# A change to a kernel

A Trainium2 kernel in raw Bass. Each change is traced through the code before it is run; then its result is given, and at the end why.

## The inputs

From the reference program:

~~~python
D_MODEL = 1024
BATCH = 1
SEQ = 512
DEPTH = 1
DEC_BATCH = 1
DEC_SEQ = 64
PAST_LEN = 1024
CHUNK = 64
Q_BLOCK = 128
FOX_HEADS = D_MODEL // 128
FOX_DH = 64
DIFF_HEADS = D_MODEL // 256
DIFF_DH = 64
FOX_W = FOX_HEADS * FOX_DH
DIFF_W = DIFF_HEADS * 2 * DIFF_DH
MIX_W = FOX_W + DIFF_W
IN_W = 3 * FOX_W + FOX_HEADS + 3 * DIFF_W
REL_BUCKETS = 32
REL_MAX_DIST = 128
PEER_HEADS = 8
PEER_KEYS = 128
PEER_EXPERTS = PEER_KEYS * PEER_KEYS
PEER_QDIM = 256
PEER_TOPK = 16
PEER_BLOCK = 128
LN_EPS = 1e-5
NEG_INF = -1e30
DEEP_ALPHA = (2 * DEPTH) ** 0.25
DEEP_BETA = (8 * DEPTH) ** -0.25
kernel_name = "hybrid_fox_diffattn_peer_stream_step"
_drawn_inputs = setup_inputs
def setup_inputs(seed: int = 0) -> dict:
    key = jax.random.key(seed)
    ks = jax.random.split(key, 32)
    f32 = jnp.float32
    nrm = lambda k, shape, s=1.0: jax.random.normal(k, shape, f32) * s
    col_scale = jnp.concatenate([
        jnp.ones((2 * FOX_W,), f32), jnp.full((FOX_W,), DEEP_BETA, f32),
        jnp.ones((FOX_HEADS + 2 * DIFF_W,), f32), jnp.full((DIFF_W,), DEEP_BETA, f32)])
    return {
        "x_prompt": nrm(ks[0], (BATCH, SEQ, D_MODEL)),
        "x_sample": nrm(ks[1], (DEC_BATCH, DEC_SEQ, D_MODEL)),
        "cache_fox_k": nrm(ks[2], (DEPTH, DEC_BATCH, PAST_LEN, FOX_HEADS, FOX_DH)),
        "cache_fox_v": nrm(ks[3], (DEPTH, DEC_BATCH, PAST_LEN, FOX_HEADS, FOX_DH), DEEP_BETA),
        "cache_fox_logf": jax.nn.log_sigmoid(jax.random.uniform(ks[4], (DEPTH, DEC_BATCH, PAST_LEN, FOX_HEADS), f32, 1.0, 5.0)),
        "cache_diff_k": nrm(ks[5], (DEPTH, DEC_BATCH, PAST_LEN, DIFF_HEADS, 2 * DIFF_DH)),
        "cache_diff_v": nrm(ks[6], (DEPTH, DEC_BATCH, PAST_LEN, DIFF_HEADS, 2 * DIFF_DH), DEEP_BETA),
        "w_in": nrm(ks[7], (DEPTH, D_MODEL, IN_W), D_MODEL ** -0.5) * col_scale,
        "b_f": jax.random.uniform(ks[8], (DEPTH, FOX_HEADS), f32, 1.0, 4.0),
        "lam_q1": nrm(ks[9], (DEPTH, DIFF_DH), 0.1),
        "lam_k1": nrm(ks[10], (DEPTH, DIFF_DH), 0.1),
        "lam_q2": nrm(ks[11], (DEPTH, DIFF_DH), 0.1),
        "lam_k2": nrm(ks[12], (DEPTH, DIFF_DH), 0.1),
        "subln_g": 1.0 + nrm(ks[13], (DEPTH, 2 * DIFF_DH), 0.02),
        "w_out": nrm(ks[14], (DEPTH, MIX_W, D_MODEL), MIX_W ** -0.5 * DEEP_BETA),
        "rel_bias": nrm(ks[15], (REL_BUCKETS, DIFF_HEADS), 0.5),
        "ln1_g": 1.0 + nrm(ks[16], (DEPTH, D_MODEL), 0.02),
        "ln1_b": nrm(ks[17], (DEPTH, D_MODEL), 0.02),
        "ln2_g": 1.0 + nrm(ks[18], (DEPTH, D_MODEL), 0.02),
        "ln2_b": nrm(ks[19], (DEPTH, D_MODEL), 0.02),
        "peer_wq": nrm(ks[20], (DEPTH, D_MODEL, PEER_HEADS * PEER_QDIM), D_MODEL ** -0.5),
        "peer_subkeys": nrm(ks[21], (DEPTH, PEER_HEADS, 2, PEER_KEYS, PEER_QDIM // 2), (PEER_QDIM // 2) ** -0.5),
        "peer_u": nrm(ks[22], (DEPTH, PEER_EXPERTS, D_MODEL), D_MODEL ** -0.5),
        "peer_v": nrm(ks[23], (DEPTH, PEER_EXPERTS, D_MODEL), DEEP_BETA),
    }
def setup_inputs(seed=0):
    import zlib
    import numpy as np
    out = dict(_drawn_inputs(seed))
    spreads = {}
    factors = {'cache_fox_logf': 12.473,
     'lam_q1': 3.017,
     'lam_k1': 4.803,
     'subln_g': 2.709,
     'ln2_g': 8.337,
     'ln2_b': 8.215,
     'cache_fox_k': 2.668}
    for name, (base, spread) in spreads.items():
        noise = np.random.default_rng([zlib.crc32(name.encode()), seed]).standard_normal(out[name].shape)
        drawn = base * np.exp(spread * noise) if base else spread * noise
        out[name] = __import__('jax').numpy.asarray(drawn.astype(out[name].dtype))
    for name, factor in factors.items():
        out[name] = (out[name] * factor).astype(out[name].dtype)
    return out
~~~

## The kernel

This version passes the check below. Parts that the changes do not touch are left out, as marked.

~~~python
from contextlib import ExitStack
import math
import numpy as np
import concourse.bass as bass
from concourse import mybir
ALU = mybir.AluOpType
ACT = mybir.ActivationFunctionType
AX = mybir.AxisListType
F32 = mybir.dt.float32
U32 = mybir.dt.uint32
P = 128
D = 1024
KT = D // P
SEQ, DEC, PAST = 512, 64, 1024
NBP = SEQ // P
NB = NBP + 1
FOX_HEADS, DH = 8, 64
GROUPS = 8
MATS = 2 * GROUPS
SKEYS = PAST + P
QSCALE = DH ** -0.5
MASKED = -1e30 / QSCALE
HEADS, NKEYS, TOPK = 8, 128, 16
HALVES = 2 * HEADS
CAND = TOPK * TOPK
SLOTS = HEADS * TOPK
NEG_MAX = -3.0e38
EPS = 1e-5
ALPHA = 2.0 ** 0.25
LAM_INIT = 0.8 - 0.6 * math.exp(-0.3 * 0)
BUCKETS, MAX_DIST = 32, 128
REACH = PAST + P
FLEN = REACH + SEQ
TPL = 2 * SEQ - P
PROMPT_PART = (REACH - (SEQ - P) - (P - 1), TPL + P - 1, P)
SAMPLE_PART = (P - (DEC - 1), PAST + DEC + DEC - 1, DEC)
SETUP_ROWS = 4
FCH = FLEN // SETUP_ROWS
SMP = NBP
LAST = NB - 1
WRING = 5
HELD = 4
X_STEPS, O_STEPS, W_STEPS = 13, 14, HEADS + 2
H_STEPS, O0_STEPS = 6, 9
def parts_of(p):
    return ((0, 1), (1, 3), (3, 8)) if p == 0 else ((0, 4), (4, 8)) if p == SMP else ((0, 8),)
def t_plan(p):
    plan, ends = [], {h1 - 1: n for n, (_, h1) in enumerate(parts_of(p))}
    rounds = [(r if r < HEADS else None, r - 1 if r else None) for r in range(HEADS + 1)]
    if p == 0:
        rounds = [(0, None), (None, 0), (1, None)] + rounds[2:]
    for r in rounds:
        plan += [("round", r, s) for s in range(4)]
        if r[1] in ends:
            plan += [("decode", ends[r[1]], s) for s in range(5)]
    return plan
def t0_marks():
    out = []
    for steps, lo, hi in ((4, -27.3, -27.0), (4, -26.9, -26.5), (5, -25.2, -24.8), (4, -24.5, -22.0), (4, -21.0, 2.0),
                          (4, 4.0, 7.0), (5, 7.0, 10.0), (25, 10.0, 38.0)):
        out += [lo + (k + 0.5) * (hi - lo) / steps for k in range(steps)]
    return out
PART_BASE = [sum(len(parts_of(q)) for q in range(p)) for p in range(NB + 1)]
def part_at(p, at):
    if p == SMP:
        return PART_BASE[NB]
    return PART_BASE[p] + 1 + next(n for n, (_, h1) in enumerate(parts_of(p)) if at < h1 * TOPK)
PART_STARTS = {(p, h0 * TOPK if p < SMP else 0) for p in range(NB) for h0, _ in parts_of(p)}
URING, VRING = 6, 6
U_MORE, V_MORE = ((368, 1), (438, 2)), ((360, 3), (430, 3))
D_MORE = ((432, 8),)
GRP = 4
MARKS = 16
DRING = 8
JSLOTS = NBP * SLOTS + DEC
U_LAG, H_LAG = 3, 2
D_LAG = U_LAG + H_LAG + GRP - 1
V_LAG = D_LAG + 3
V_AT = V_LAG - U_LAG
J_STEPS = JSLOTS + V_LAG
def part_of(k):
    return min(k // SLOTS, NBP)
def on_tensor(k):
    p = part_of(k)
    at = k - p * SLOTS
    if p == SMP:
        return True
    if at < 3:
        return False
    if 350 <= k < 380:
        return k % 2 == 0
    lo, hi = (52, 116) if p == SMP - 1 else (62, 122)
    return lo <= at < hi or k % 3 != 2
X_PSUM = 440
PE_COUNT = [0]
for _k in range(JSLOTS):
    PE_COUNT.append(PE_COUNT[-1] + on_tensor(_k))
def ring_plan(count, first, more):
    order, had, last, plan, n = list(range(first)), {}, {}, [], first
    more = dict(more)
    for k in range(count):
        if k in more:
            order = list(range(n, n + more[k])) + order
            n += more[k]
        b = order.pop(0)
        order.append(b)
        plan.append((b, last.get(b), had.get(b, 0)))
        last[b], had[b] = k, had.get(b, 0) + 1
    return plan
U_PLAN = ring_plan(JSLOTS, URING, U_MORE)
V_PLAN = ring_plan(JSLOTS, VRING, V_MORE)
D_PLAN = ring_plan(PE_COUNT[JSLOTS], DRING, [(PE_COUNT[k], n) for k, n in D_MORE])
U_BUFS, V_BUFS = (first + sum(n for _, n in more) for first, more in ((URING, U_MORE), (VRING, V_MORE)))
def nkeys(p):
    return PAST + DEC if p == SMP else (p + 1) * P
def rounds_of(p):
    t = -(-nkeys(p) // P)
    return [(c, min(4, t - c)) for c in range(0, t, 4)]
def mats(p):
    return GROUPS if p == SMP else MATS
def a_steps(p):
    return 3 * (GROUPS - 1) + 10 if p == SMP else MATS + 5
def a_end(p):
    return MATS * p + mats(p)
BAND = 32
BIAS_ROW = SEQ + P - 1
T_ROUNDS = [mats(p) * len(rounds_of(p)) for p in range(NB)]
BLOCK_1 = (5, 26), (26, 54), (54, 65), (65, 81), (70, 122)
BLOCKS = (-30, 6), (6, 46), (46, 60), (60, 78), (66, 121)
def mid_slots(p):
    x, a = (BLOCK_1 if p == 1 else BLOCKS)[0:2]
    return range((p - 1) * SLOTS + x[1], (p - 1) * SLOTS + a[1] - 4)
MID_OF = {k: p for p in range(1, SMP) for k in mid_slots(p)}
T_BASE = [sum(T_ROUNDS[:p]) for p in range(NB + 1)]
def spans():
    out = [("j", 0, J_STEPS, 0.0, float(J_STEPS))]
    for p in range(NB):
        if p == 0:
            x, a, o, w, t = (-100.0, -72.0), (-79.2, -45.0), (-45.0, -30.0), (-30.0, -20.0), (-27.3, 40.0)
            out.append(("h", 0, H_STEPS, -58.5, -46.0))
        elif p == SMP:
            x, a, o, w, t = (335.0, 361.0), (361.0, 403.0), (403.0, 417.0), (417.0, 433.0), (422.0, 488.0)
        else:
            x, a, o, w, t = ((p - 1) * SLOTS + np.array(BLOCK_1 if p == 1 else BLOCKS)).astype(float)
            out.append(("c", p, 1, x[1], x[1] + 1.0))
        out += [("x", p, X_STEPS) + tuple(x), ("a", p, a_steps(p)) + tuple(a), ("o", p, O_STEPS if p else O0_STEPS) + tuple(o),
                ("w", p, W_STEPS) + tuple(w), ("t", p, len(t_plan(p))) + tuple(t)]
        end = float(min((p + 1) * SLOTS, JSLOTS) + V_LAG)
        late = 4.0 if p == SMP - 1 else 0.0
        out.append(("f", p, 1, end + 1.0 + late, end + 2.0 + late))
        rows = 433.0 if p == SMP - 2 else end + 4.0 + late if p > SMP - 2 else (p + 1) * SLOTS + 78.0
        out.append(("n", p, 2, rows, rows + (3.0 if p in (1, SMP) else 10.0)))
    out.append(("c", 0, 2, 434.0, 446.0))
    return out
def weave(lanes):
    marks = []
    for name, p, steps, lo, hi in spans():
        marks += [(m, name, p) for m in (t0_marks() if (name, p) == ("t", 0) else
                                         [lo + (k + 0.5) * (hi - lo) / steps for k in range(steps)])]
    live = {}
    for _, name, p in sorted(marks):
        if name in lanes:
            if (name, p) not in live:
                live[name, p] = lanes[name](p)
            next(live[name, p])
    for lane in live.values():
        assert next(lane, None) is None
EARLY = 14
EARLY_AT = {("wo", 4): 6, ("wo", 5): 1, ("wo", 6): 1, ("wo", 7): 1, ("wq", 0): 1, ("wq", 1): 1, ("wq", 2): 1, ("wq", 3): 1, ("wq", 4): 1}
def x_tiles(p):
    return [("qk", i) for i in range(EARLY if p == 1 else 0, MATS)] + [("wv", i) for i in range(HELD, 8)]
def y_tiles(p):
    att = []
    if p == SMP:
        for g in range(GROUPS):
            att += [("ck", g), ("cv", g)]
    return att + [("wo", i) for i in range(KT)] + [("wq", i) for i in range(HALVES)]
STREAM = [(p,) + t for p in range(NB) for t in x_tiles(p) + y_tiles(p)]
WHERE = {t: n for n, t in enumerate(STREAM)}
def build(nc, a, o, scr):
    with ExitStack() as ctx:
        def sb(name, shape, dt=F32):
            return ctx.enter_context(nc.sbuf_tensor(name, shape, dt))
        def sem(name):
            return ctx.enter_context(nc.semaphore(name))
# ... lines 186 to 213 left out
        NK = PAST + DEC
        logit_s = [kv[:, n * NK:(n + 1) * NK] for n in range(2)]
        pT_s = [kv[:, 2 * NK + n * SKEYS:2 * NK + (n + 1) * SKEYS].rearrange("p (c q) -> p c q", q=P) for n in range(2)]
        late = 2 * NK + 2 * SKEYS
# ... lines 218 to 273 left out
        acc = ctx.enter_context(nc.psum_tensor("acc", [P, D], F32))
        mixer = ctx.enter_context(nc.psum_tensor("mixer", [P, 6 * 512], F32))
# ... lines 276 to 376 left out
        def wait(eng, semaphore, value):
            if value > 0:
                eng.wait_ge(semaphore, value)
        class Chain:
            def __init__(self, eng, semaphore):
                self.eng, self.sem, self.n = eng, semaphore, 0
            def link(self, ins):
                self.n += 1
                ins.then_inc(self.sem, 1)
                self.eng.wait_ge(self.sem, self.n)
        def slot(p, kind, i):
            return wring[:, WHERE[(p, kind, i)] % WRING, :]
        def landed(pe, p, kind, i):
            if p == 1 and kind == "qk" and i < EARLY:
                pe.wait_ge(early_in[i], 16)
                return early[i]
            n = WHERE[(p, kind, i)]
            pe.wait_ge(w_in[n % WRING], 16 * (n // WRING + 1))
            return wring[:, n % WRING, :]
        def on_scalar(m):
            return m < FOX_HEADS or m % 2 == 0
        def head_out(eng, p, m):
            if p == SMP:
                eng.wait_ge(oA_out, 12 * SMP + m + 1)
            elif on_scalar(m):
                eng.wait_ge(oA_out, 12 * p + (m + 1 if m < FOX_HEADS else FOX_HEADS + (m - FOX_HEADS) // 2 + 1))
            else:
                eng.wait_ge(oD_out, 4 * p + (m - FOX_HEADS) // 2 + 1)
        def row_added(eng, k):
            if on_tensor(k):
                eng.wait_ge(vP_used, PE_COUNT[k + 1])
            else:
                eng.wait_ge(vD_used, k + 1 - PE_COUNT[k + 1])
        def keys_gone(eng):
            eng.wait_ge(o_done, MATS * SMP)
            eng.wait_ge(out_k, 16 * SMP)
            eng.wait_ge(out_v, 16 * SMP)
        def load(sp, p, kind, i):
            n = WHERE[(p, kind, i)]
            if n >= WRING:
                p0, kind0, i0 = STREAM[n - WRING]
                semaphore, value = {
                    "qk": (qk_done, MATS * p0 + i0 + 1),
                    "wv": (v_done, 8 * p0 + i0 + 1),
                    "ck": (s_done, MATS * p0 + i0 + 1),
                    "cv": (o_done, MATS * p0 + i0 + 1),
# ... lines 423 to 425 left out
                sp.wait_ge(semaphore, value)
            src = {"qk": "w_qk", "wv": "w_v", "wo": "w_out", "wq": "w_pq", "ck": "c_k", "cv": "c_v"}[kind]
            sp.dma_start(wring[:, n % WRING, :], a[src][i]).then_inc(w_in[n % WRING], 16)
        def x_sync(sp, p):
            wait(sp, wo_done, KT * p)
            sp.dma_start(xT[:, :, :].rearrange("p c q -> p (c q)"), a["xT"][p * P:(p + 1) * P, :]).then_inc(xT_in, 16)
            if p == SMP:
                sp.wait_ge(s_done, MATS * SMP)
                sp.dma_start(d_neg[96:96 + FOX_HEADS, 0:PAST], a["c_logf"]).then_inc(lf_in, 16)
            for kind, i in x_tiles(p):
                load(sp, p, kind, i)
                if p == 0 and (kind, i) == ("qk", 0):
                    sp.dma_start(wg[:, :, :].rearrange("p c n -> p (c n)"), a["w_g"]).then_inc(s_const, 16)
                    sp.dma_start(gbias[:, :], a["b_f"]).then_inc(s_const, 16)
                if p == 0 and (kind, i) == ("qk", 2):
                    sp.dma_start(onehot_r, a["onehot"]).then_inc(s_rel, 16)
                    sp.dma_start(relb, a["rel"]).then_inc(s_rel, 16)
                    sp.dma_start(lam_v[:, :, :].rearrange("p c n -> p (c n)"), a["lam"]).then_inc(s_lamin, 16)
                if p >= 3 and (kind, i) == ("qk", 7):
                    y_store(sp, p - 3)
                if p == 0 and (kind, i) in (("qk", 4), ("qk", 6), ("qk", 8), ("qk", 10)):
                    t = i // 2 - 2
                    sp.dma_start(held[:, t, :], a["w_v"][t]).then_inc(held_in, 16)
        def sample_bias(sp, h):
            if h >= 2:
                sp.wait_ge(max_done, MATS * SMP + FOX_HEADS // 2 + h - 1)
            _, n_, copies = SAMPLE_PART
            src = bass.AP(scr["srows"].tensor, h * copies * (n_ + 1) + copies - 1, [[n_, DEC], [1, PAST + DEC]])
            for r in (0, DEC):
                sp.dma_start(bias_s[1 + h % 2][r:r + DEC, 0:PAST + DEC], src).then_inc(sbias_in[h % 2], 16)
        def stores(sp, p):
# ... lines 457 to 469 left out
        def y_sync(sp, p):
# ... lines 471 to 478 left out
            ahead = 0
            for n, (kind, i) in enumerate(y_tiles(p)):
                load(sp, p, kind, i)
                for t in range(ahead, ahead + (EARLY_AT.get((kind, i), 0) if p == 0 else 0)):
                    if t == 2:
                        sp.wait_ge(s_row, SETUP_ROWS)
# ... lines 485 to 487 left out
                    ahead += 1
                if (kind, i) == ("wo", 3):
                    stores(sp, p)
                if (kind, i) in (("cv", 5), ("cv", 6)):
                    sample_bias(sp, i - 3)
        def y_store(sp, p):
            frames = DEC if p == SMP else P
            sp.wait_ge(y_done, p + 1)
            sp.dma_start(o["y"][p * P:p * P + frames, :], y_acc[p % 2][0:frames, :]).then_inc(out_y[p % 2], 16)
        def norm_row(pe, row, banks):
            for hf, bank in enumerate(banks):
                last = pe.matmul(bank, ident[64:96, 64 + row:65 + row].broadcast_to([32, P]),
                                 d_neg[64:96, hf * 512:(hf + 1) * 512], start=True, stop=True)
            return last
        def wide_row(pe, row, hf, bank):
            return pe.matmul(bank, ident[:, 64 + row:65 + row].broadcast_to([P, P]), d_neg[:, hf * 512:(hf + 1) * 512],
                             start=True, stop=True)
        def keep_warm(pe, n):
            for _ in range(n):
                pe.matmul(ps_t[:, :], ident[:, :], d_neg[:, 0:512], start=True, stop=True)
        def bias_rows(pe, rows):
            pe.wait_ge(s_rel, 32)
            for c in rows:
                wait(pe, s_rowc, c - 1)
                pe.matmul(ps_s[0:4, c % 2 * 512:c % 2 * 512 + FCH], relb, onehot_r[:, c * FCH:(c + 1) * FCH], start=True, stop=True)\
                    .then_inc(s_row, 1)
        def x_tensor(pe, p):
            frames = DEC if p == SMP else P
            pe.wait_ge(xT_in, 16 * (p + 1))
            wait(pe, qh_out, HEADS * p)
            wait(pe, t_out, T_BASE[p])
            wait(pe, y_done, p - 2)
# ... lines 520 to 552 left out
        def turned(p, n):
            return ps_o[:, 0, :] if p == SMP and n % 2 else ps_t[:, :]
        def head_sums(p, m, width):
            return ps_o[:, 1 if p else m % 2, 0:width]
        def ready(pe, p):
            pe.wait_ge(q_out, 4 * (p + 1))
            pe.wait_ge(k_out, 2 * (p + 1))
            pe.wait_ge(d_done, p + 1)
            if p == 0:
                pe.wait_ge(s_pad, 1)
                pe.wait_ge(s_made, 6)
                pe.wait_ge(ln_in, 16)
            wait(pe, sc_out, HEADS * p)
        def a_tensor(pe, p):
            nk, tb = nkeys(p), T_BASE[p]
# ... lines 568 to 580 left out
            def transposes(m):
                if not 0 <= m < MATS:
                    return
                pe.wait_ge(exp_done, MATS * p + m + 1)
                wait(pe, t_out, tb + m)
                for j in range(nk // P):
                    last = pe.transpose(turned(p, m)[:, j * P:(j + 1) * P], logit_p[m % 3][:, j * P:(j + 1) * P], ident[:, :])
                last.then_inc(t_done, 1)
# ... lines 589 to 663 left out
        def h_tensor(pe, _):
            pe.wait_ge(oA_out, FOX_HEADS)
            for c in range(4):
                last = pe.transpose(ps_s[:, D + c * P:D + (c + 1) * P], x1[0][:, c * P:(c + 1) * P], ident[:, :])
            last.then_inc(mixF_done, 1)
            yield
            yield
            pe.wait_ge(mixF_out, 1)
            for c in range(4):
                wo_tile(pe, 0, c, mixT0, acc_p)
                yield
        def wo_tile(pe, p, c, mix, sums):
            w = landed(pe, p, "wo", c)
            for hf in range(2):
                last = pe.matmul(sums[hf], mix[:, c, :], w[:, hf * 512:(hf + 1) * 512], start=c == 0, stop=c == KT - 1)
            last.then_inc(wo_done, 1)
            if c == 0:
                for k in range(KT):
                    pe.matmul(sums[k // 4][:, k % 4 * P:(k % 4 + 1) * P], xT[:, k, :], ident_a[:, :], start=False, stop=False)
# ... lines 683 to 722 left out
        def o_tensor(pe, p):
# ... lines 724 to 728 left out
            for c in range(KT):
                last = pe.transpose(ps_s[:, c * P:c * P + frames], x1[p % 3][0:frames, c * P:(c + 1) * P], ident[0:frames, 0:frames])
            last.then_inc(mixT_done, 1)
            yield
            yield
            head_out(pe, p, mats(p) - 2)
            head_out(pe, p, mats(p) - 1)
            if p < SMP:
                pe.wait_ge(u_used, mid_slots(p).stop)
            pe.wait_ge(mixT_out, p + 1)
            for c in range(KT):
                wo_tile(pe, p, c, mixT, [ps_o[:, hf, :] for hf in range(2)])
                if c == 3:
                    yield
            norm_row(pe, 0, [ps_s[:, 0:512], ps_s[:, 512:D]]).then_inc(ln1_row, 1)
            for _ in range(4):
                yield
            pe.wait_ge(attn_read, p)
            norm_row(pe, 1, [ps_o[:, hf, :] for hf in range(2)]).then_inc(ln1_row, 1)
            yield
            yield
            pe.wait_ge(x1_done, p + 1)
            for c in range(KT):
                last = pe.transpose(ps_s[:, c * P:(c + 1) * P], x1[p % 3][:, c * P:(c + 1) * P], ident[:, :])
            last.then_inc(x1T_done, 1)
            yield
            yield
        def w_tensor(pe, p):
            def key_scores(h):
                pe.wait_ge(qh_out, HEADS * p + h + 1)
                if h >= 2:
                    pe.wait_ge(sc_out, HEADS * p + h - 1)
                for j in range(2):
                    last = pe.matmul(ps_s[:, h % 2 * 512 + j * P:h % 2 * 512 + (j + 1) * P], qh[h % 2][:, j * P:(j + 1) * P],
                                     sub_k[:, 2 * h + j, :], start=True, stop=True)
                last.then_inc(sc_done, 1)
            if p == 0:
                pe.wait_ge(s_subk, 16)
            pe.wait_ge(x1T_out, p + 1)
            for t in range(W_STEPS):
                if t < HEADS:
                    if t >= 2:
                        pe.wait_ge(qh_out, HEADS * p + t - 1)
                    for j in range(2):
                        if (p, t, j) == (0, 1, 1):
# ... lines 774 to 778 left out
                        last.then_inc(qh_done, 1)
                if 0 <= t - 1 < HEADS and (p, t) != (0, 1):
                    key_scores(t - 1)
                yield
        def j_tensor(pe, _):
            for j in range(J_STEPS):
                v = j - V_LAG
                if v >= 0 and on_tensor(v):
                    p, n = part_of(v), PE_COUNT[v]
                    first = n == PE_COUNT[p * SLOTS]
                    last_one = PE_COUNT[v + 1] == PE_COUNT[min((p + 1) * SLOTS, JSLOTS)]
                    sums = acc_s if p == SMP else acc_p
                    if first and p == SMP:
                        pe.wait_ge(y_done, SMP - 1)
                    elif first:
# ... lines 794 to 802 left out
        def n_tensor(pe, p):
            pe.wait_ge(sc_out, HEADS * min(p + 3, NB))
            pe.wait_ge(t_out, T_BASE[min(p + 3, NB)])
            wait(pe, y_done, p)
            if p >= SMP - 1:
                pe.wait_ge(u_used, SMP * SLOTS)
                pe.wait_ge(acc_read, SMP)
                norm_row(pe, 2, [ps_o[:, hf, :] for hf in range(2)])
# ... lines 811 to 845 left out
        def mixed_free(act, p):
            if p >= 3:
                act.wait_ge(u_used, (p - 2) * SLOTS)
                act.wait_ge(acc_made, p - 2)
        def a_scalar(act, p):
            nk, tb = nkeys(p), T_BASE[p]
            mixed = x1[p % 3]
            def exps(m):
                if not 0 <= m < MATS:
                    return
                act.wait_ge(max_done, MATS * p + m + 1)
                rows = logit_p[m % 3][:, 0:nk]
                nc.scalar.activation(rows, rows, ACT.Exp, scale=-1.0, bias=neg_max[:, m:m + 1], accum_out=row_sum[:, m:m + 1])\
                    .then_inc(exp_done, 1)
            def move_pT(m):
                if not 0 <= m < MATS:
                    return
                if m >= 2:
                    act.wait_ge(o_done, MATS * p + m - 1)
                act.wait_ge(t_done, tb + m + 1)
                nc.scalar.copy(pT2[m % 2][:, 0:nk // P, :], turned(p, m)[:, 0:nk].rearrange("p (c q) -> p c q", q=P)).then_inc(t_out, 1)
            def output(m):
                if not (0 <= m < MATS and on_scalar(m)):
                    return
                if m == 0:
                    mixed_free(act, p)
                width = DH if m < FOX_HEADS else P
                col = m * DH if m < FOX_HEADS else m // 2 * P
                act.wait_ge(inv_done, MATS * p + m + 1)
                act.wait_ge(o_done, MATS * p + m + 1)
                nc.scalar.activation(mixed[:, col:col + width], head_sums(p, m, width), ACT.Copy,
                                     scale=row_inv[:, m:m + 1]).then_inc(oA_out, 1)
# ... lines 878 to 882 left out
        def sample_scalar(act, p):
# ... lines 884 to 886 left out
            def exps(g_):
                if not 0 <= g_ < GROUPS:
                    return
                act.wait_ge(max_done, MATS * p + g_ + 1)
                rows = logit_s[g_ % 2][:, 0:nk]
                nc.scalar.activation(rows, rows, ACT.Exp, scale=-1.0, bias=neg_max[:, g_:g_ + 1], accum_out=row_sum[:, g_:g_ + 1])\
                    .then_inc(exp_done, 1)
            def move_pT(g_, r):
                if not 0 <= g_ < GROUPS:
                    return
                c0, n = rounds[r]
                keys = min(P, nk - c0 * P)
                if g_ >= 2 and r == 0:
                    act.wait_ge(o_done, MATS * p + g_ - 1)
                act.wait_ge(t_done, tb + nr * g_ + r + 1)
                nc.scalar.copy(pT_s[g_ % 2][0:keys, c0:c0 + n, :],
                               turned(p, nr * g_ + r)[0:keys, 0:n * P].rearrange("p (c q) -> p c q", q=P)).then_inc(t_out, 1)
            def output(g_):
# ... lines 905 to 912 left out
                first = mixed[0:DEC, g_ * P:g_ * P + width]
                other = mixed[0:DEC, g_ * P + DH:(g_ + 1) * P] if fox else second[:, at:at + P]
                nc.scalar.activation(first, ps_o[0:DEC, 1, 0:width], ACT.Copy, scale=row_inv[0:DEC, g_:g_ + 1])
                nc.scalar.activation(other, ps_o[DEC:P, 1, P - width:P], ACT.Copy, scale=row_inv[DEC:P, g_:g_ + 1]).then_inc(oA_out, 1)
# ... lines 917 to 925 left out
        def h_scalar(act, _):
            for t in range(H_STEPS):
                if t == 1:
                    act.wait_ge(mixF_done, 1)
                    nc.scalar.copy(mixT0[:, 0:4, :], ps_s[:, D:D + 512].rearrange("p (c q) -> p c q", q=P)).then_inc(mixF_out, 1)
                yield
# ... lines 932 to 954 left out
        def o_scalar(act, p):
            frames = DEC if p == SMP else P
            for t in range(O_STEPS):
                if t == 1:
                    act.wait_ge(rms_v, p + 1)
                    nc.scalar.activation(ms4[0:frames, 1, :], ms4[0:frames, 0, :], ACT.Sqrt, scale=1.0 / P, bias=eps[0:frames, 0:1])\
                        .then_inc(rms_r, 1)
                if t == 4:
                    act.wait_ge(mixT_done, p + 1)
                    act.wait_ge(o_done, a_end(p))
                    for q in range(0, P, frames):
                        last = nc.scalar.copy(mixT[:, :, q:q + frames],
                                              ps_s[:, 0:D].rearrange("p (c q) -> p c q", q=P)[:, :, 0:frames])
                    last.then_inc(mixT_out, 1)
                if t == 8:
                    act.wait_ge(ln_v, p + 1)
                    nc.scalar.activation(rstd[:, 0:1], mv[:, 1:2], ACT.Sqrt, bias=eps[:, 0:1]).then_inc(ln_r, 1)
                if t == 13:
                    act.wait_ge(x1T_done, p + 1)
                    act.wait_ge(wo_done, KT * (p + 1))
                    nc.scalar.copy(mixT[:, :, :], ps_s[:, 0:D].rearrange("p (c q) -> p c q", q=P)).then_inc(x1T_out, 1)
                yield
        def w_scalar(act, p):
            def query(h):
                if 0 <= h < HEADS:
                    act.wait_ge(qh_done, HALVES * p + 2 * h + 2)
                    if h >= 2:
                        act.wait_ge(sc_done, HEADS * p + h - 1)
                    nc.scalar.copy(qh[h % 2][:, 0:2 * P], ps_o[:, h % 2, 0:2 * P]).then_inc(qh_out, 1)
            def score(h):
                if 0 <= h < HEADS:
                    act.wait_ge(sc_done, HEADS * p + h + 1)
                    if h == 0:
                        wait(act, pick_done, PART_BASE[p])
                    nc.scalar.copy(sc_flat[:, h * 2 * P:(h + 1) * 2 * P], ps_s[:, h % 2 * 512:h % 2 * 512 + 2 * P]).then_inc(sc_out, 1)
            for t in range(W_STEPS):
                if (p, t) == (0, 2):
                    score(0)
# ... lines 993 to 996 left out
        def t_scalar(act, p):
            for kind, n, s in t_plan(p):
                if (kind, s) == ("decode", 0):
                    act.wait_ge(top_done, PART_BASE[p] + n + 1)
                    h0, h1 = parts_of(p)[n]
                    nc.scalar.activation(g_next[:, h0 * TOPK:h1 * TOPK], best_v[:, h0:h1, :].rearrange("p h k -> p (h k)"),
                                         ACT.Exp).then_inc(gexp_done, 1)
                yield
        def j_scalar(act, _):
            for j in range(J_STEPS):
                k = j - U_LAG - H_LAG
                if 0 <= k < JSLOTS and k % GRP == GRP - 1:
                    s = k - GRP + 1
                    p, c = part_of(k), s % MARKS
                    at = s - p * SLOTS
                    act.wait_ge(u_used, k + 1)
                    if s >= MARKS:
                        act.wait_ge(coef_done, (k - MARKS) // GRP + 1)
                    nc.scalar.activation(act_h[:, c:c + GRP], hid[:, c:c + GRP], ACT.Gelu).then_inc(gelu_done, 1)
                    if (p, at) in PART_STARTS:
                        act.wait_ge(pick_done, part_at(p, at))
                    if s >= MARKS:
                        wait(act, diag_done, PE_COUNT[k - MARKS + 1])
                        wait(act, vD_used, k - MARKS + 1 - PE_COUNT[k - MARKS + 1])
                    act.wait_ge(gelu_done, k // GRP + 1)
                    for i in range(GRP):
                        last = nc.scalar.activation(coef[:, c + i:c + i + 1], act_h[:, c + i:c + i + 1], ACT.Copy,
                                                    scale=g[p % 2][:, at + i:at + i + 1])
                    last.then_inc(coef_done, 1)
                    act.wait_ge(coef_done, k // GRP + 1)
# ... lines 1027 to 1046 left out
        def f_scalar(act, p):
            act.wait_ge(ln2_v, p + 1)
            nc.scalar.activation(rstd2[:, p % 2, 0:1], mv2[:, p % 2, 1:2], ACT.Sqrt, bias=eps[:, 0:1]).then_inc(ln2_r, 1)
            yield
        def c_scalar(act, p):
            if p:
# ... lines 1053 to 1058 left out
                return
            act.wait_ge(qh_out, HEADS * NB)
            act.wait_ge(x1_done, NB)
            for hf in range(2):
                nc.scalar.copy(ps_o[:, hf, :], x1[(SMP - 1) % 3][:, hf * 512:(hf + 1) * 512]).then_inc(x_copied, 1)
            yield
            act.wait_ge(sc_out, HEADS * NB)
            act.wait_ge(y_done, SMP - 1)
            for hf in range(2):
                nc.scalar.copy(ps_s[:, hf * 512:(hf + 1) * 512], x1[SMP % 3][:, hf * 512:(hf + 1) * 512]).then_inc(x_copied, 1)
            yield
        def x_vector(dve, p, chain):
# ... lines 1071 to 1073 left out
            for t in range(X_STEPS):
                if t == 1:
# ... lines 1076 to 1082 left out
                    link(nc.vector.tensor_scalar(na, z, -1.0, None, ALU.mult))
                    nc.vector.tensor_tensor(na, na, z, ALU.min).then_inc(gate_z, 1)
                if t == 3:
                    dve.wait_ge(gate_e, p + 1)
# ... lines 1087 to 1094 left out
                if t == 7:
                    link(nc.vector.tensor_tensor(l, l, t5, ALU.mult))
                    link(nc.vector.tensor_tensor(l, l, na, ALU.add))
                    link(nc.vector.tensor_tensor(l, l, e, ALU.mult))
                    nc.vector.scalar_tensor_tensor(lf_row, z, 0.0, l, ALU.min, ALU.subtract).then_inc(logf_done, 1)
                if t == 9:
                    dve.wait_ge(logf_done, p + 1)
# ... lines 1102 to 1126 left out
        def a_vector(dve, p, chain):
            nk, tb, link = nkeys(p), T_BASE[p], chain.link
            mixed = x1[p % 3]
            def logits(m):
# ... lines 1131 to 1134 left out
                if m == 0:
                    wait(dve, sc_done, HEADS * p)
                    if p == 0:
                        dve.wait_ge(s_tmask, 2)
# ... lines 1139 to 1147 left out
            def inverse(m):
                if not 0 <= m < MATS:
                    return
                dve.wait_ge(exp_done, MATS * p + m + 1)
                last = nc.vector.reciprocal(row_inv[:, m:m + 1], row_sum[:, m:m + 1])
                if not on_scalar(m):
                    link(last)
                    last = nc.vector.tensor_scalar(row_inv[:, m:m + 1], row_inv[:, m:m + 1], lam_s[:, 5:6], None, ALU.mult)
                last.then_inc(inv_done, 1)
            def merge(m):
                if not 0 <= m < MATS or on_scalar(m):
                    return
                dst = mixed[:, m // 2 * P:(m // 2 + 1) * P]
                dve.wait_ge(inv_done, MATS * p + m + 1)
                dve.wait_ge(o_done, MATS * p + m + 1)
                head_out(dve, p, m - 1)
                nc.vector.scalar_tensor_tensor(dst, head_sums(p, m, P), row_inv[:, m:m + 1], dst, ALU.mult, ALU.add)\
                    .then_inc(oD_out, 1)
# ... lines 1166 to 1185 left out
            def inverse(g_):
                if not 0 <= g_ < GROUPS:
                    return
                dve.wait_ge(exp_done, MATS * p + g_ + 1)
                last = nc.vector.reciprocal(row_inv[:, g_:g_ + 1], row_sum[:, g_:g_ + 1])
                if g_ >= FOX_HEADS // 2:
                    link(last)
                    last = nc.vector.tensor_scalar(row_inv[DEC:P, g_:g_ + 1], row_inv[DEC:P, g_:g_ + 1], lam_s[DEC:P, 5:6], None, ALU.mult)
                last.then_inc(inv_done, 1)
# ... lines 1195 to 1240 left out
        def o_vector(dve, p, chain):
# ... lines 1242 to 1244 left out
            for t in range(O_STEPS):
# ... lines 1246 to 1249 left out
                        link(nc.vector.tensor_tensor(df, df, second, ALU.add))
                    else:
                        dve.wait_ge(oD_out, 4 * (p + 1))
                        dve.wait_ge(oA_out, 12 * (p + 1))
                    link(nc.vector.tensor_tensor(y_sq[r, :], df, df, ALU.mult))
                    nc.vector.tensor_reduce(ms4[r, 0, :], y_sq[r, :].rearrange("p (h n) -> p h n", h=4), AX.X, ALU.add).then_inc(rms_v, 1)
                if t == 2:
                    dve.wait_ge(rms_r, p + 1)
                    link(nc.vector.reciprocal(ms4[r, 2, :], ms4[r, 1, :]))
                    d4 = mixed[r, 512:D].rearrange("p (h n) -> p h n", h=4)
                    link(nc.vector.tensor_tensor(d4, d4, ms4[r, 2, :].unsqueeze(2).broadcast_to([frames, 4, P]), ALU.mult))
                    nc.vector.tensor_tensor(d4, d4, subln[r, :].unsqueeze(1).broadcast_to([frames, 4, P]), ALU.mult).then_inc(mix_done, 1)
                if t == 7:
                    dve.wait_ge(wo_done, KT * (p + 1))
                    for hf in range(2):
                        last = nc.vector.bn_stats(stats[:, hf, :], ps_o[:, hf, :])
                    link(last)
                    nc.vector.bn_aggr(mv[:, :], stats[:, :, :].rearrange("p a n -> p (a n)")).then_inc(ln_v, 1)
                if t == 9:
                    dve.wait_ge(ln_r, p + 1)
                    link(nc.vector.reciprocal(rstd[:, 1:2], rstd[:, 0:1]))
                    nc.vector.tensor_scalar(mixed[:, :], ps_o2, mv[:, 0:1], rstd[:, 1:2], ALU.subtract, ALU.mult).then_inc(attn_read, 1)
                    dve.wait_ge(attn_read, p)
                    dve.wait_ge(ln1_row, 2 * p + 1)
                    link(nc.vector.tensor_tensor(mixed[:, :], mixed[:, :], ps_s[:, 0:D], ALU.mult))
                if t == 11:
                    dve.wait_ge(ln1_row, 2 * p + 2)
                    nc.vector.tensor_tensor(mixed[:, :], mixed[:, :], ps_o2, ALU.add).then_inc(x1_done, 1)
                yield
        def t_vector(dve, p, chain):
            link = chain.link
            tv = top_v[:, :, :].rearrange("p (h a) k -> p h a k", a=2)
            ti = top_i[:, :, :].rearrange("p (h a) k -> p h a k", a=2)
            c3 = cand[:, :].rearrange("p (i j) -> p i j", j=TOPK)
            g3 = g_next[:, :].rearrange("p (h k) -> p h k", k=TOPK)
            flat = best_i[:, :, :].rearrange("p h k -> p (h k)")
            def last_eight(h):
                return nc.vector.max_index(best_i[:, h, 8:16], best_v[:, h, 8:16], cand2[:, :])
            def search(heads, s):
                r, h = heads
                halves = (2 * r, 2 * r + 1) if r is not None else ()
                if s == 0:
                    for n in halves:
                        dve.wait_ge(sc_out, HEADS * p + r + 1)
                        last = nc.vector.max(top_v[:, n, 0:8], sc[:, n, :])
                    if h is not None:
                        if h and all(h1 != h for _, h1 in parts_of(p)):
                            last_eight(h - 1)
                        last = nc.vector.tensor_tensor(c3, tv[:, h, 0, :].unsqueeze(2).broadcast_to([P, TOPK, TOPK]),
# ... lines 1299 to 1327 left out
                def same(half):
                    link(nc.vector.tensor_tensor(oh3, pick[:, half, cols].unsqueeze(2).broadcast_to([P, nh * TOPK, TOPK]),
                                                 iota16[:, :].unsqueeze(1).broadcast_to([P, nh * TOPK, TOPK]), ALU.is_equal))
                def number(half):
                    link(nc.vector.tensor_tensor(oh4, oh4, ti[:, h0:h1, half, :].unsqueeze(2).broadcast_to([P, nh, TOPK, TOPK]),
                                                 ALU.mult))
# ... lines 1334 to 1399 left out
        def f_vector(dve, p, chain):
            link, y, n = chain.link, y_acc[p % 2], p % 2
            end = min((p + 1) * SLOTS, JSLOTS)
            dve.wait_ge(vP_used, PE_COUNT[end])
            wait(dve, vD_used, end - PE_COUNT[end])
            if p == SMP:
                dve.wait_ge(acc_made, NB)
# ... lines 1407 to 1418 left out
        def n_vector(dve, p, chain):
            link, y, n = chain.link, y_acc[p % 2], p % 2
            dve.wait_ge(ln2_r, p + 1)
            link(nc.vector.reciprocal(rstd2[:, n, 1:2], rstd2[:, n, 0:1]))
            link(nc.vector.tensor_scalar(y[:, :], y[:, :], mv2[:, n, 0:1], rstd2[:, n, 1:2], ALU.subtract, ALU.mult))
            yield
            dve.wait_ge(ln2_row, p + 1)
            link(nc.vector.tensor_tensor(y[:, :], y[:, :], ps_o2 if p >= SMP - 1 else ps_s[:, 0:D], ALU.mult))
            bs = acc_p if p >= SMP - 1 else acc_s
            link(nc.vector.tensor_tensor(y[:, 0:512], y[:, 0:512], bs[0], ALU.add))
            nc.vector.tensor_tensor(y[:, 512:D], y[:, 512:D], bs[1], ALU.add).then_inc(y_done, 1)
            yield
        def gather(pool, table, k):
# ... lines 1432 to 1434 left out
            if table == "peer_u":
                if (p, at) in PART_STARTS:
                    pool.wait_ge(idx_done, part_at(p, at))
                buf, landed_, own = u_buf[b], u_in[b], b < URING
                if before is not None:
# ... lines 1440 to 1451 left out
            pool.indirect_dma_start(buf, None, a[table],
                                    bass.IndirectOffsetOnAxis(ap=idx[p % 2][:, at:at + 1], axis=0)).then_inc(landed_, 16)
        block = ctx.enter_context(nc.Block())
        @block.sync
# ... lines 1456 to 1504 left out
            def copies(first, n, copies_, name, h, signal):
                dst = bass.AP(scr[name].tensor, h * copies_ * (n + 1), [[n + 1, copies_], [1, n]])
                src = bass.AP(scr["row"].tensor, h * FLEN + first, [[0, copies_], [1, n]])
                pool.dma_start(dst, src).then_inc(signal, 16)
# ... lines 1509 to 1530 left out
        def _(pe):
            weave({"x": lambda p: x_tensor(pe, p), "a": lambda p: sample_tensor(pe, p) if p == SMP else a_tensor(pe, p), "h": lambda p: h_tensor(pe, p), "o": lambda p: o_tensor(pe, p) if p else o0_tensor(pe), "w": lambda p: w_tensor(pe, p), "j": lambda p: j_tensor(pe, p),
                   "n": lambda p: n_tensor(pe, p)})
        @block.scalar
        def _(act):
            for c in range(SETUP_ROWS):
                act.wait_ge(s_row, c + 1)
                nc.scalar.mul(row_stage[:, c * FCH:(c + 1) * FCH], ps_s[0:4, c % 2 * 512:c % 2 * 512 + FCH], 1.0 / QSCALE)\
                    .then_inc(s_rowc, 1)
            act.wait_ge(s_lam, 1)
            act.wait_ge(s_made, 1)
            nc.scalar.activation(lam_s[:, 2:4], lam_s[:, 0:2], ACT.Exp).then_inc(s_lame, 1)
            weave({"x": lambda p: x_scalar(act, p), "a": lambda p: sample_scalar(act, p) if p == SMP else a_scalar(act, p), "h": lambda p: h_scalar(act, p), "o": lambda p: o_scalar(act, p) if p else o0_scalar(act), "w": lambda p: w_scalar(act, p), "t": lambda p: t_scalar(act, p),
                   "j": lambda p: j_scalar(act, p), "f": lambda p: f_scalar(act, p), "c": lambda p: c_scalar(act, p)})
# ... lines 1545 to 1560 left out
            def o_lane(p):
                if p == 0:
                    dve.wait_ge(s_subln, 16)
                    chain.link(nc.vector.tensor_scalar(subln[:, :], subln[:, :], 1.0 - LAM_INIT, None, ALU.mult))
                return o_vector(dve, p, chain) if p else o0_vector(dve, chain)
            weave({"x": lambda p: x_vector(dve, p, chain), "a": lambda p: sample_vector(dve, p, chain) if p == SMP else a_vector(dve, p, chain), "o": o_lane, "t": lambda p: t_vector(dve, p, chain),
                   "j": lambda p: j_vector(dve, p), "f": lambda p: f_vector(dve, p, chain), "n": lambda p: n_vector(dve, p, chain)})
def _bucket(rel):
    half, exact = BUCKETS // 2, BUCKETS // 4
    n = abs(rel)
    steps = sum(n ** (half - exact) >= exact ** (half - exact) * (MAX_DIST // exact) ** k for k in range(1, half - exact))
    return (half if rel > 0 else 0) + (n if n < exact else exact + steps)
def kernel(**inputs):
# ... lines 1574 to 1576 left out
    def blocks(v):
        s = v[1]
        return np.concatenate([v[0].reshape(NBP, P, D), np.concatenate([s, s])[None]])
    def tiled(w):
        k, n = w.shape
        return w.reshape(k // P, P, n // P, P).transpose(2, 1, 0, 3).reshape(n // P, P, -1)
# ... lines 1583 to 1611 left out
    ins = {k: nc.dram_tensor(f"in_{k}", v.shape, mybir.dt.from_np(v.dtype), kind="ExternalInput").ap()
           for k, v in arrays.items()}
    o = {k: nc.dram_tensor(f"out_{k}", s, F32, kind="ExternalOutput").ap() for k, s in outs.items()}
    scr = {k: nc.dram_tensor(f"scr_{k}", s, F32, kind="Internal").ap()
# ... lines 1616 to 1623 left out
    for rows, t in ((slice(0, SEQ), SEQ), (slice(SEQ, SEQ + DEC), DEC)):
# ... lines 1625 to 1628 left out
~~~

## The check

Each version is built for the chip and then run in the instruction-level simulator with its race detector on. The run must end, and the outputs must be finite and agree with the reference within bounds. A version can fail by a data race, a semaphore race, a deadlock, NaN or inf, wrong values, a read of memory that it has not written, or a refusal by the build. The simulator fills memory that was never written with NaN and refuses most reads of bytes that still belong to an earlier tile.

## Change 1, to the kernel above

~~~diff
--- before.py
+++ after.py
@@ -40,7 +40,7 @@
 LAST = NB - 1
 WRING = 5
 HELD = 4
-X_STEPS, O_STEPS, W_STEPS = 13, 14, HEADS + 2
+X_STEPS, O_STEPS, W_STEPS = 13, 21, HEADS + 2
 H_STEPS, O0_STEPS = 6, 9
 def parts_of(p):
     return ((0, 1), (1, 3), (3, 8)) if p == 0 else ((0, 4), (4, 8)) if p == SMP else ((0, 8),)
@@ -67,8 +67,8 @@
     return PART_BASE[p] + 1 + next(n for n, (_, h1) in enumerate(parts_of(p)) if at < h1 * TOPK)
 PART_STARTS = {(p, h0 * TOPK if p < SMP else 0) for p in range(NB) for h0, _ in parts_of(p)}
 URING, VRING = 6, 6
-U_MORE, V_MORE = ((368, 1), (438, 2)), ((360, 3), (430, 3))
-D_MORE = ((432, 8),)
+U_MORE, V_MORE = ((368, 1), (441, 2)), ((360, 3), (433, 3))
+D_MORE = ((435, 8),)
 GRP = 4
 MARKS = 16
 DRING = 8
@@ -80,6 +80,7 @@
 J_STEPS = JSLOTS + V_LAG
 def part_of(k):
     return min(k // SLOTS, NBP)
+OUT_ROWS = 42, 34
 def on_tensor(k):
     p = part_of(k)
     at = k - p * SLOTS
@@ -87,11 +88,11 @@
         return True
     if at < 3:
         return False
-    if 350 <= k < 380:
+    if 350 <= k < 380 or OUT_ROWS[min(p, 1)] <= at < OUT_ROWS[min(p, 1)] + 18 and p < SMP - 1 or 392 <= k < 412:
         return k % 2 == 0
     lo, hi = (52, 116) if p == SMP - 1 else (62, 122)
     return lo <= at < hi or k % 3 != 2
-X_PSUM = 440
+X_PSUM = 443
 PE_COUNT = [0]
 for _k in range(JSLOTS):
     PE_COUNT.append(PE_COUNT[-1] + on_tensor(_k))
@@ -125,8 +126,8 @@
 BAND = 32
 BIAS_ROW = SEQ + P - 1
 T_ROUNDS = [mats(p) * len(rounds_of(p)) for p in range(NB)]
-BLOCK_1 = (5, 26), (26, 54), (54, 65), (65, 81), (70, 122)
-BLOCKS = (-30, 6), (6, 46), (46, 60), (60, 78), (66, 121)
+BLOCK_1 = (5, 26), (26, 52), (52, 67), (67, 83), (72, 122)
+BLOCKS = (-30, 5), (5, 44), (44, 62), (62, 79), (67.5, 121)
 def mid_slots(p):
     x, a = (BLOCK_1 if p == 1 else BLOCKS)[0:2]
     return range((p - 1) * SLOTS + x[1], (p - 1) * SLOTS + a[1] - 4)
@@ -139,7 +140,7 @@
             x, a, o, w, t = (-100.0, -72.0), (-79.2, -45.0), (-45.0, -30.0), (-30.0, -20.0), (-27.3, 40.0)
             out.append(("h", 0, H_STEPS, -58.5, -46.0))
         elif p == SMP:
-            x, a, o, w, t = (335.0, 361.0), (361.0, 403.0), (403.0, 417.0), (417.0, 433.0), (422.0, 488.0)
+            x, a, o, w, t = (338.0, 361.0), (361.0, 402.0), (402.0, 420.0), (420.0, 436.0), (425.0, 488.0)
         else:
             x, a, o, w, t = ((p - 1) * SLOTS + np.array(BLOCK_1 if p == 1 else BLOCKS)).astype(float)
             out.append(("c", p, 1, x[1], x[1] + 1.0))
@@ -148,9 +149,9 @@
         end = float(min((p + 1) * SLOTS, JSLOTS) + V_LAG)
         late = 4.0 if p == SMP - 1 else 0.0
         out.append(("f", p, 1, end + 1.0 + late, end + 2.0 + late))
-        rows = 433.0 if p == SMP - 2 else end + 4.0 + late if p > SMP - 2 else (p + 1) * SLOTS + 78.0
+        rows = 436.0 if p == SMP - 2 else end + 4.0 + late if p > SMP - 2 else (p + 1) * SLOTS + 79.5
         out.append(("n", p, 2, rows, rows + (3.0 if p in (1, SMP) else 10.0)))
-    out.append(("c", 0, 2, 434.0, 446.0))
+    out.append(("c", 0, 2, 437.0, 449.0))
     return out
 def weave(lanes):
     marks = []
@@ -441,7 +442,7 @@
                     sp.dma_start(onehot_r, a["onehot"]).then_inc(s_rel, 16)
                     sp.dma_start(relb, a["rel"]).then_inc(s_rel, 16)
                     sp.dma_start(lam_v[:, :, :].rearrange("p c n -> p (c n)"), a["lam"]).then_inc(s_lamin, 16)
-                if p >= 3 and (kind, i) == ("qk", 7):
+                if (p, kind, i) in ((3, "qk", 7), (SMP, "wv", 4)):
                     y_store(sp, p - 3)
                 if p == 0 and (kind, i) in (("qk", 4), ("qk", 6), ("qk", 8), ("qk", 10)):
                     t = i // 2 - 2
@@ -738,10 +739,10 @@
             pe.wait_ge(mixT_out, p + 1)
             for c in range(KT):
                 wo_tile(pe, p, c, mixT, [ps_o[:, hf, :] for hf in range(2)])
-                if c == 3:
+                if c < KT - 1:
                     yield
             norm_row(pe, 0, [ps_s[:, 0:512], ps_s[:, 512:D]]).then_inc(ln1_row, 1)
-            for _ in range(4):
+            for _ in range(5):
                 yield
             pe.wait_ge(attn_read, p)
             norm_row(pe, 1, [ps_o[:, hf, :] for hf in range(2)]).then_inc(ln1_row, 1)
@@ -966,10 +967,10 @@
                         last = nc.scalar.copy(mixT[:, :, q:q + frames],
                                               ps_s[:, 0:D].rearrange("p (c q) -> p c q", q=P)[:, :, 0:frames])
                     last.then_inc(mixT_out, 1)
-                if t == 8:
+                if t == 15:
                     act.wait_ge(ln_v, p + 1)
                     nc.scalar.activation(rstd[:, 0:1], mv[:, 1:2], ACT.Sqrt, bias=eps[:, 0:1]).then_inc(ln_r, 1)
-                if t == 13:
+                if t == 20:
                     act.wait_ge(x1T_done, p + 1)
                     act.wait_ge(wo_done, KT * (p + 1))
                     nc.scalar.copy(mixT[:, :, :], ps_s[:, 0:D].rearrange("p (c q) -> p c q", q=P)).then_inc(x1T_out, 1)
@@ -1259,20 +1260,20 @@
                     d4 = mixed[r, 512:D].rearrange("p (h n) -> p h n", h=4)
                     link(nc.vector.tensor_tensor(d4, d4, ms4[r, 2, :].unsqueeze(2).broadcast_to([frames, 4, P]), ALU.mult))
                     nc.vector.tensor_tensor(d4, d4, subln[r, :].unsqueeze(1).broadcast_to([frames, 4, P]), ALU.mult).then_inc(mix_done, 1)
-                if t == 7:
+                if t == 14:
                     dve.wait_ge(wo_done, KT * (p + 1))
                     for hf in range(2):
                         last = nc.vector.bn_stats(stats[:, hf, :], ps_o[:, hf, :])
                     link(last)
                     nc.vector.bn_aggr(mv[:, :], stats[:, :, :].rearrange("p a n -> p (a n)")).then_inc(ln_v, 1)
-                if t == 9:
+                if t == 16:
                     dve.wait_ge(ln_r, p + 1)
                     link(nc.vector.reciprocal(rstd[:, 1:2], rstd[:, 0:1]))
                     nc.vector.tensor_scalar(mixed[:, :], ps_o2, mv[:, 0:1], rstd[:, 1:2], ALU.subtract, ALU.mult).then_inc(attn_read, 1)
                     dve.wait_ge(attn_read, p)
                     dve.wait_ge(ln1_row, 2 * p + 1)
                     link(nc.vector.tensor_tensor(mixed[:, :], mixed[:, :], ps_s[:, 0:D], ALU.mult))
-                if t == 11:
+                if t == 18:
                     dve.wait_ge(ln1_row, 2 * p + 2)
                     nc.vector.tensor_tensor(mixed[:, :], mixed[:, :], ps_o2, ALU.add).then_inc(x1_done, 1)
                 yield
~~~

### Trace

**1. Hunks in order.**
- `O_STEPS` 14 → 21: yields required of the "o" lane for p ≥ 1 on three engines.
- `U_MORE` 438 → 441, `V_MORE` 430 → 433, `D_MORE` 432 → 435: the slots at which ring buffers are added.
- `OUT_ROWS` and `on_tensor`: which slots' rows go to TensorE or VectorE; feeds `PE_COUNT`, `D_PLAN`.
- `X_PSUM` 440 → 443.
- `BLOCK_1`, `BLOCKS`, the SMP spans, the "n" rows and ("c", 0): interleaving only, plus `mid_slots`.
- `y_store(sp, 1)` moves from ("qk", 7) to ("wv", 4): `y_acc[1]`, `y_done`, `out_y[1]`.
- `o_tensor`: a yield after each of tiles 0..6, five yields after the first `norm_row`; ps_o, ps_s.
- `o_scalar`: 8 → 15, 13 → 20. `o_vector`: 7, 9, 11 → 14, 16, 18.

**2. Does o_tensor still yield the right number of times?** `weave` calls `next(live[name, p])` once per mark, so too few yields raise StopIteration in the build. Printed yields before: 2 + 1 + 4 + 2 + 2 = 11, against 14 steps, so the left-out lines 724–728 must supply three. After: 2 + 7 + 5 + 2 + 2 = 18, plus the same three, 21. `o_scalar` and `o_vector` loop over `range(O_STEPS)`. Block 0 uses `O0_STEPS` and separate functions. The count matches.

**3. Step contents of "o" after the change.** Taking the three hidden yields as coming first:

| step | engine | work |
|---|---|---|
| 0, 2 | VectorE | squares, then mix_done |
| 3 | TensorE | transposes to ps_s, mixT_done |
| 4 | ScalarE | copies ps_s to mixT, mixT_out |
| 5..12 | TensorE | tiles 0..7; step 12 adds norm_row 0 |
| 14 | VectorE | waits wo_done, ln_v |
| 15 | ScalarE | ln_r |
| 16 | VectorE | attn_read, ln1_row 2p+1 |
| 17 | TensorE | waits attn_read, norm_row 1 |
| 18 | VectorE | waits ln1_row 2p+2, x1_done |
| 19 | TensorE | waits x1_done, transposes |
| 20 | ScalarE | waits x1T_done, wo_done |

Every wait is met by an earlier step. TensorE, ScalarE and VectorE sort the same marks, so among these three a producer that is earlier in that global order cannot close a cycle with its consumer. The chain is acyclic.

**4. Can something else touch ps_o or ps_s between tiles, now that seven gaps exist?** `wo_tile` accumulates with `start=c == 0`, and a foreign `start=True` in the same bank would clear written-bits. Block 2 has "o" at 128 + 44..62. The other lanes with TensorE work are "j", "n", "x", "a", "w" and, for block 0 only, "h". The "a" lane ends at 44; "w" begins at 62; the next "x" begins at relative 98; "n" for block 0 begins at 128 + 79.5. Only "j" overlaps, and its printed sums are `acc_s` or `acc_p`; TensorE issues it between tiles, in program order. Its remaining lines are left out. The old code already allowed "j" after tile 3. Before tile 0, `pe.wait_ge(u_used, mid_slots(p).stop)` drains the mid slots.

ps_s: `norm_row` 0 at step 12 overwrites bytes that ScalarE read at step 4; tile 0 comes after `pe.wait_ge(mixT_out, p + 1)`. ps_o: `norm_row` 1 follows `pe.wait_ge(attn_read, p)`, after VectorE's read of `ps_o2`. mixT: its second write waits `wo_done, KT * (p + 1)`. Ordered by semaphores, not by spacing.

**5. mid_slots.** BLOCK_1 gives range(26, 48). Block 2 gives 128 + 5 to 128 + 40; the entries used are integers, so `range` accepts them, and 67.5 is not used there. Stop 40: with U_LAG 3 slot 39 is near time 42.5, and tile 0 is at 44 + 5.5·18/21 = 48.7. Block 1: slot 47 near 50.5, tile 0 at 55.9. The "c" copy for a block is at x[1] + 0.5 = 5.5, before slot 5 near 8.5; before it was 6.5 against 9.5. c_scalar's block copy is left out, but its place relative to the first mid slot is unchanged.

**6. Handover o → w → t.** Block 2: ScalarE step 20 at 44 + 20.5·0.857 = 61.6, first "w" at 62.85. Block 1: 66.6 against 67.8. SMP: 419.6 against 420.8. In w_scalar the score steps are partly left out; if score h is at step h + 2, score 0 of block 2 is at 62.85 + 3.4 = 66.25, and round 0 of "t" is at 67.5 + 0.65 = 68.15; SMP has 424.0 against 425.7. Rounds are about 5.2 apart and scores 1.7, so later rounds only gain margin. No inversion.

**7. The "n" rows.** n(0) marks are 210 and 215; its `sc_out` 24 needs block 2's last "w" mark, 206.15. Block 3's "x" starts after 226 and waits y_done 1. n(1) spans 3: marks 336.25 and 337.75; `sc_out` 32 is from 334.15. The SMP "x" begins at 338.9 and waits y_done 2, produced at 337.75. n(2): marks 438.5 and 443.5; `sc_out` 40 needs SMP's last "w" mark, 435.2. ("c", 0) marks 440 and 446: the second waits y_done 3 from 443.5. All producers come first.

**8. Does the +3 on rings and X_PSUM stay consistent?** SMP "w" ends at 436, was 433; n(2) and c(0) move by 3, and so do U_MORE 441, V_MORE 433, D_MORE 435 and X_PSUM 443. Slot 443 is read near 446.5, after the copy at 440. Work through 436 needs `u` only to about slot 433 and `v` to 425, both below the new buffers' first slots, so a Pool wait for w's end would not block w. The guard lines in `gather` are left out. Groups of four: slot 435 is a group's last, 443 too; `j_scalar` takes `k % GRP == GRP - 1` whatever these constants are, so residue plays no part there.

**9. on_tensor.** p = 0: at 42..59; p = 1, 2: at 34..51; p = 3: slots 392..411; even slots to TensorE. `at < 3` still returns False first, so VectorE has the opening rows of each part. `PE_COUNT` and `D_PLAN` are computed from the same function, as are the `row_added`, `diag_done` and `vD_used` targets: with k = 44, TensorE; k = 45, VectorE with `k + 1 - PE_COUNT[k + 1]`. Does any part lose its first or last TensorE row? `first` and `last_one` derive from `PE_COUNT`, and slot 3 (3 % 3 = 0) is still TensorE's. `OUT_ROWS[min(p, 1)]` stays in range. Counts agree on every engine.

**10. The moved y_store(1).** SMP's x_tiles are qk 0..15, then wv 4..7, so ("wv", 4) occurs once; p = 3 keeps `y_store(sp, 0)`. Stores 2, 3 and 4 were not in this condition. It waits y_done 2, already needed by SMP's `x_tensor`, so holding the queue there makes no cycle. `y_acc[1]` is next written for slots from 384, near 392, while "x" ends at 361; the out_y wait for it is not printed.

**11. Weighing.** No fault was found. The riskiest access is ps_o accumulation spread over eight steps, and ps_s rewritten by `norm_row`; `mixT_out`, the `u_used` wait and program order on TensorE close them. The residual risk lies in left-out ring guards, whose relative timings all move by the same 3. The forecast is a pass.

Verdict before the run: it passes the check (chance of passing: 83 in 100).

### Result

The version passed the check. It also gave the right result on a Trainium2 chip.

## Why change 1 passed

A near version deadlocked:

~~~text
DeadlockException: Deadlock detected!
simulate(): machine quiescent with 15 timeline(s) still parked — deadlock:
  Core 0: PE waits for ACT, ACT waits for SP, SP waits for PE.
  Core 0: PE is stuck at I-9292 (Matmult, kernel.py:640): t_out (Sem162) is 84 and must be >= 85. ACT I-12753 (TensorCopy, kernel.py:903) would add 1, but comes 1 instruction after I-12751, where ACT is stuck; 3 more instructions would add to it.
  Core 0: ACT is stuck at I-12751 (Activation, kernel.py:1037): out_y1 (Sem233) is 0 and must be >= 16. SP I-583 (DMACopy, kernel.py:497) would add 16, but comes 26 instructions after I-531, where SP is stuck.
[cut]
~~~

From that version to this one:

~~~diff
--- before.py
+++ after.py
@@ -443,5 +443,5 @@
                     sp.dma_start(relb, a["rel"]).then_inc(s_rel, 16)
                     sp.dma_start(lam_v[:, :, :].rearrange("p c n -> p (c n)"), a["lam"]).then_inc(s_lamin, 16)
-                if (p, kind, i) in ((3, "qk", 7), (SMP, "wv", 3)):
+                if (p, kind, i) in ((3, "qk", 7), (SMP, "wv", 4)):
                     y_store(sp, p - 3)
                 if p == 0 and (kind, i) in (("qk", 4), ("qk", 6), ("qk", 8), ("qk", 10)):
~~~

The store of block 1 now depends on one tuple in `if (p, kind, i) in ((3, "qk", 7), (SMP, "wv", 4)):`. It runs only if that tile is in the SMP load list. `x_tiles` yields `[("wv", i) for i in range(HELD, 8)]` with `HELD = 4`, so wv 4..7 are loaded and the test is true once. Tiles wv 0..3 are in `held`.

The near version named `(SMP, "wv", 3)`, which never occurs. So `y_store(sp, 1)` is not issued there. Its increment `then_inc(out_y[p % 2], 16)` with p = 1 is then missing, and the message shows it: "out_y1 (Sem233) is 0 and must be >= 16". The next increment, I-583, likely block 3's store, comes 26 instructions after I-531, where SP is stuck. The message closes the cycle: PE waits for ACT on `t_out`, ACT for SP, SP for PE. The exact wait at I-531 is not named, and ACT's wait stands in left-out lines.

In the passing version the store waits `y_done` 2, which `x_tensor` also needs through `wait(pe, y_done, p - 2)`, so it adds no cycle. The rule, from the code and message: a guarded increment needs its guard to match. The o-lane yields also fit: 18 printed plus three implied by the old 14 make 21.

The trace in hindsight. Step 10 decided it: it listed wv 4..7 and found the match once. Step 9 is false in "VectorE has the opening rows of each part": for SMP, `if p == SMP: return True` comes before the `at < 3` test, so TensorE has them. Step 11 is false in "all move by the same 3": 368 and 360 stay, and the SMP "a" start stays at 361.0. Neither harms the outcome. Steps 2 and 3 inferred three hidden yields; steps 4, 5, 6, 8 and 10 rested partly on left-out lines. The pass settles, for this run, the ring guards and the unseen out_y wait; the near version's message shows such a wait exists.

To carry over. When a DMA with a semaphore increment is issued under a test on loop items, expand the list that the loop really walks and check that the tested item occurs in it exactly once before the first wait on that increment.
